# A change to a kernel

A Trainium2 kernel in Tile for eight cores. Each change is traced through the code before it is run; then its result is given, and at the end why.

## The inputs

From the reference program:

~~~python
D_MODEL = 1024
BATCH = 1
SEQ = 512
DEPTH = 1
CONV_WIDTH = D_MODEL // 2
CONV_KERNEL = 31
N_HEADS = 8
HEAD_DIM = 64
ATT_WIDTH = N_HEADS * HEAD_DIM
N_BRANCH = 2
D_FF = -(-8 * D_MODEL // (3 * 256)) * 256
IN_COLS = 2 * CONV_WIDTH + 3 * ATT_WIDTH + N_BRANCH * D_MODEL
Q_BLOCK = 128
EPS = 1e-6
FOX_HEADS = 8
FOX_WIDTH = FOX_HEADS * HEAD_DIM
DIFF_HEADS = 4
DIFF_QK_DIM = 64
DIFF_V_DIM = 2 * DIFF_QK_DIM
DIFF_WIDTH = DIFF_HEADS * DIFF_V_DIM
MIX_WIDTH = FOX_WIDTH + DIFF_WIDTH
D_FF_2 = ((8 * D_MODEL + 767) // 768) * 256
BLOCK_Q = 128
NEG_INF = -1e30
SPLIT_SIZES = (
    FOX_WIDTH,
    FOX_WIDTH,
    FOX_WIDTH,
    FOX_HEADS,
    2 * DIFF_HEADS * DIFF_QK_DIM,
    2 * DIFF_HEADS * DIFF_QK_DIM,
    DIFF_WIDTH,
)
IN_WIDTH = sum(SPLIT_SIZES)
_drawn_inputs = setup_float32
def setup_float32(seed=0):
    out = dict(first_inputs(seed))
    for name, value in second_inputs(seed + 1).items():
        if name != "x":
            out[name + "_2"] = value
    return out
def setup_float32(seed=0):
    import zlib
    import numpy as np
    out = dict(_drawn_inputs(seed))
    spreads = {}
    factors = {'pre_mix_g': 4.247,
     'post_mix_g': 4.002,
     'pre_ffn_g': 4.256,
     'post_ffn_g': 5.415,
     'conv_b': 4.513,
     'conv_ln_g': 7.31,
     'conv_ln_b': 7.859,
     'mix_norm_g_2': 4.346,
     'lambda_q1_2': 200.0,
     'lambda_k1_2': 4.554,
     'lambda_q2_2': 84.72,
     'lambda_k2_2': 23.272,
     'diff_norm_g_2': 24.225,
     'ffn_norm_g_2': 5.349,
     'final_norm_g_2': 23.182}
    for name, (base, spread) in spreads.items():
        noise = np.random.default_rng([zlib.crc32(name.encode()), seed]).standard_normal(out[name].shape)
        drawn = base * np.exp(spread * noise) if base else spread * noise
        out[name] = __import__('jax').numpy.asarray(drawn.astype(out[name].dtype))
    for name, factor in factors.items():
        out[name] = (out[name] * factor).astype(out[name].dtype)
    return out
def setup_inputs():
    return {k: jnp.asarray(v).astype(jnp.bfloat16) for k, v in setup_float32(0).items()}
~~~

## The kernel

This version passes the check below.

~~~python
import contextlib
import ml_dtypes
import numpy as np
from concourse import bass, mybir
BF = mybir.dt.bfloat16
H = mybir.dt.float16
F32 = mybir.dt.float32
A = mybir.ActivationFunctionType
OP = mybir.AluOpType
AX = mybir.AxisListType
G = [list(range(8))]
ALL = ("core_a", "core_b", "hbm")
EPS = 1e-6
NEG = -1e30
def input_shard_spec():
    return {
        "ada_w": (None, ALL, None),
        "c": (None, ALL),
        "conv_w": (None, None, ALL),
        "conv_b": (None, ALL),
        "w_ffn_out": (None, ALL, None),
        "b_forget_2": (None, ALL),
        "w_gate_2": (None, None, ALL),
        "w_up_2": (None, None, ALL),
        "w_down_2": (None, ALL, None),
    }
I32 = mybir.dt.int32
ET = mybir.EngineType
def _consts():
    b = ml_dtypes.bfloat16
    i = np.arange(128)
    up = lambda m: m.astype(np.float32)
    ident = np.eye(128, dtype=np.float32)
    ones = np.ones((128, 128), np.float32)
    negtri = -up(i[:, None] >= i[None, :])
    mask_s = np.where(i[:, None] >= i[None, :], NEG, 0.0)
    mask_q = np.where(i[None, :] > i[:, None], NEG, 0.0)
    id2 = 0.5 * up((i[:, None] % 64) == np.arange(64)[None, :])
    tri = up(i[:, None] <= i[None, :])
    cb = np.concatenate([negtri, -ones, mask_s, mask_q, tri, id2], 1).astype(b)
    t = np.arange(512, dtype=np.float64)
    kd = np.zeros((8, 2, 512), np.float16)
    for r in range(8):
        v = t * 2.0 ** (-2.0 * (r // 2 + 1))
        hi = v.astype(np.float16)
        kd[r, 0] = hi
        kd[r, 1] = v - hi.astype(np.float64)
    return ident.astype(b), cb, kd
def kernel(tc, ins, outs):
    nc = tc.nc
    out = outs[0]
    pid = nc.partition_id()
    id_np, cb_np, kd_np = _consts()
    id_d = nc.inline_tensor(id_np, name="c_id")
    cb_d = nc.inline_tensor(cb_np, name="c_cb")
    kd_d = nc.inline_tensor(kd_np, name="c_kd")
    order = {ET.PE, ET.Activation, ET.DVE, ET.Pool, ET.SP}
    with (
        tc.sbuf_pool(name="sb", bufs=1) as sb,
        tc.psum_pool(name="ps", bufs=8) as pp,
        contextlib.ExitStack() as region,
    ):
        region.enter_context(tc.manual_schedule(engines=order))
        V_, S_, P_, T_ = nc.vector, nc.scalar, nc.gpsimd, nc.tensor
        def T(name, shape, dt=BF, tag=None, bufs=1):
            return sb.tile(shape, dt, name=name, tag=tag or name, bufs=bufs)
        def bank(dt=F32):
            return pp.tile([128, 512 if dt == F32 else 1024], dt, tag="b", name="bank")
        def exch(pairs, **kw):
            with tc.collective(replica_groups=G, shared_outs=[o for o, _ in pairs], sems=len(pairs)) as cc:
                inc = [
                    cc.remote_dma_broadcast_einops(o, i, remote_sem=q, **kw) for q, (o, i) in zip(cc.sems, pairs)
                ]
                for q, n, (o, _) in zip(cc.sems, inc, pairs):
                    cc.wait_inc(q, n, acquire=[o])
        def lnexp():
            S_.preload_act_table_set("natural_log_exp_and_others")
        crow = T("crow", [1, 128])
        nc.sync.dma_start(out=crow[:], in_=ins["c"][0:1, :])
        ada = T("ada", [128, 6144], tag="ada")
        S_.dma_start(out=ada[:, 0:2048], in_=ins["ada_w"][0, :, 0:2048])
        ident = T("ident", [128, 128])
        nc.sync.dma_start(out=ident[:], in_=id_d[:, :])
        vecA = T("vecA", [64, 128])
        vecB = T("vecB", [64, 128])
        vo = {}
        def load_vecs(eng, tile, col, items):
            r0 = 0
            for name, rows in items:
                src = ins[name]
                d = tile[r0:r0 + rows, :]
                if name == "final_norm_g_2":
                    v = src[:].rearrange("(r c) -> r c", c=128)
                elif name in ("conv_ln_g", "conv_ln_b"):
                    v = src[0, :].rearrange("(r a p) -> a r p", r=8, a=4)
                    d = d.rearrange("a (r p) -> a r p", r=8)
                else:
                    v = src[0, :].rearrange("(r c) -> r c", c=128)
                eng.dma_start(out=d, in_=v)
                vo[name] = col + r0
                r0 += rows
        P_.memset(vecA[:], 0.0)
        xt = T("xt", [128, 4, 1024], tag="wo")
        xsrc = ins["x"][0].rearrange("(i p) d -> p i d", p=128)
        for i in range(4):
            (nc.sync if i % 2 else S_).dma_start(out=xt[:, i, :], in_=xsrc[:, i, :])
        load_vecs(P_, vecA, 0, [("ada_b", 48), ("pre_mix_g", 8)])
        w1 = T("w1", [128, 8, 320], tag="w1")
        w_in = ins["w_in"][0]
        src = w_in[:, 0:2560].rearrange("(k p) (j c) -> p k j c", p=128, j=5)
        for k in range(8):
            nc.sync.dma_start(
                out=w1[:, k, :].rearrange("p (j c) -> p j c", j=5), in_=src[:, k, :, bass.ds(pid * 64, 64)]
            )
        cwr = T("cwr", [33, 2, 64])
        P_.memset(cwr[:], 0.0)
        P_.memset(vecB[:], 0.0)
        for n, lo, hi in (("conv_w", 0, 31), ("conv_b", 32, 33)):
            src = ins[n][0] if n == "conv_w" else ins[n][0:1, :]
            P_.dma_start(out=cwr[lo:hi, :, :], in_=src.unsqueeze(1).to_broadcast([hi - lo, 2, 64]))
        wg1 = T("wg1", [128, 8, 256])
        cb = T("cb", [128, 704])
        nc.sync.dma_start(out=cb[:], in_=cb_d[:, :])
        for k in range(4):
            nc.sync.dma_start(
                out=wg1[:, 2 * k:2 * k + 2, :],
                in_=w_in[256 * k:256 * k + 256, 2560:4608].rearrange("(k p) c -> p k c", p=128)[
                    :, :, bass.ds(pid * 256, 256)
                ],
            )
        negtri, negones, mask_s, mask_q, tri = [cb[:, 128 * j:128 * j + 128] for j in range(5)]
        id2 = cb[:, 640:704]
        xs_tok = T("xs_tok", [64, 1024])
        nc.sync.dma_start(out=xs_tok[:], in_=ins["x"][0, bass.ds(pid * 64, 64), :])
        for j in range(8):
            lo = 2048 + 512 * j
            nc.sync.dma_start(out=ada[:, lo:lo + 512], in_=ins["ada_w"][0, :, lo:lo + 512])
        def rows(dst, src):
            for h in range(2):
                nc.sync.dma_start(out=dst[:, 512 * h:512 * h + 512], in_=src[:, 512 * h:512 * h + 512])
        wco = T("wco", [128, 4, 1024])
        wao = T("wao", [128, 4, 1024])
        for t, n in ((wco, "w_conv_out"), (wao, "w_att_out")):
            for a in range(4):
                src = ins[n][0].rearrange("(r a p) c -> a r p c", r=8, a=4)[a]
                for h in range(2):
                    z = slice(512 * h, 512 * h + 512)
                    nc.sync.dma_start(out=t[:, a, z], in_=src[:, :, z])
        wo = T("wo", [128, 8, 1024], tag="wo")
        for k in range(8):
            rows(wo[:, k, :], ins["w_o"][0, 128 * k:128 * k + 128, :])
        wf = T("wf", [128, 8, 2, 352])
        fsrc = ins["w_ffn_in"][0].rearrange("(k p) (j c) -> p k j c", p=128, j=2)
        for k in range(8):
            nc.sync.dma_start(out=wf[:, k, :, :], in_=fsrc[:, k, :, bass.ds(pid * 352, 352)])
        wd = T("wd", [128, 3, 1024], tag="wd")
        for m, q in enumerate((128, 128, 96)):
            rows(wd[0:q, m, :], ins["w_ffn_out"][0, 128 * m:128 * m + q, :])
        w2 = T("w2", [128, 8, 449], tag="w1")
        w_in2 = ins["w_in_2"][0].rearrange("(k p) c -> p k c", p=128)
        fj = w_in2[:, :, 0:1536].rearrange("p k (j c) -> p k j c", j=3)
        dj = w_in2[:, :, 1544:2568].rearrange("p k (j c) -> p k j c", j=2)
        for k in range(8):
            nc.sync.dma_start(
                out=w2[:, k, 0:192].rearrange("p (j c) -> p j c", j=3), in_=fj[:, k, :, bass.ds(pid * 64, 64)]
            )
            nc.sync.dma_start(
                out=w2[:, k, 193:321].rearrange("p (j c) -> p j c", j=2), in_=dj[:, k, :, bass.ds(pid * 64, 64)]
            )
        nc.sync.dma_start(out=w2[:, :, 192:193], in_=w_in2[:, :, 1536:1544][:, :, bass.ds(pid, 1)])
        nc.sync.dma_start(
            out=w2[:, :, 321:449], in_=w_in2[:, :, 2568:3080][:, :, bass.ds((pid // 2) * 128, 128)]
        )
        wo2 = T("wo2", [128, 8, 1024])
        for a in range(4):
            src = ins["w_out_2"][0, 0:512, :].rearrange("(r a p) c -> a r p c", r=8, a=4)[a]
            for h in range(2):
                z = slice(512 * h, 512 * h + 512)
                nc.sync.dma_start(out=wo2[:, a, z], in_=src[:, :, z])
        for a in range(4):
            rows(wo2[:, 4 + a, :], ins["w_out_2"][0, 512 + 128 * a:640 + 128 * a, :])
        wf2 = T("wf2", [128, 8, 2, 352], tag="ada")
        for k in range(8):
            for j, n in enumerate(("w_gate_2", "w_up_2")):
                nc.sync.dma_start(out=wf2[:, k, j, :], in_=ins[n][0, 128 * k:128 * k + 128, :])
        wd2 = T("wd2", [128, 3, 1024], tag="wd")
        for m, q in enumerate((128, 128, 96)):
            rows(wd2[0:q, m, :], ins["w_down_2"][0, 128 * m:128 * m + q, :])
        o1024 = T("o1024", [128, 128])
        o512 = T("o512", [128, 128])
        o128 = T("o128", [128, 128])
        ones = T("ones", [128, 128])
        zer = T("zer", [128, 512])
        V_.memset(zer[:], 0.0)
        V_.memset(ones[:], 1.0)
        epst = T("epst", [128, 1], F32)
        def warm(n):
            p = bank()
            for _ in range(n):
                T_.matmul(p[:], lhsT=zer[:, 0:128], rhs=zer[:], start=True, stop=True)
        warm(5)
        V_.memset(epst[:], EPS)
        V_.memset(o1024[:], 1.0 / 1024)
        V_.memset(o512[:], 1.0 / 512)
        V_.memset(o128[:], 1.0 / 128)
        lnexp()
        def rsqrt(dst, src, scale=1.0, bias=None):
            p = dst.shape[0]
            tmp = T("lnt", [128, 256], F32)
            t = tmp[0:p, 0:dst.shape[1]]
            S_.activation(out=t, in_=src, func=A.Ln, scale=scale, bias=epst[0:p, :] if bias is None else bias)
            S_.activation(out=dst, in_=t, func=A.Exp, scale=-0.5)
        U = T("U", [128, 560], H)
        P_.memset(U[:], 0.0)
        idh = T("idh", [128, 128], H)
        vT = T("vT", [128, 128], F32)
        pc_ = bank()
        T_.matmul(pc_[:, 0:1], lhsT=crow[:], rhs=ones[0:1, 0:1], start=True, stop=True)
        def V(name, n):
            return vT[:, vo[name]:vo[name] + n]
        ce = T("ce", [128, 2], F32)
        cact = T("cact", [128, 2])
        V_.tensor_scalar(out=ce[:, 0:1], in0=pc_[:, 0:1], scalar1=-1.0, scalar2=80.0, op0=OP.mult, op1=OP.min)
        S_.activation(out=ce[:, 0:1], in_=ce[:, 0:1], func=A.Exp)
        V_.tensor_scalar(out=ce[:, 0:1], in0=ce[:, 0:1], scalar1=1.0, scalar2=None, op0=OP.add)
        V_.reciprocal(ce[:, 0:1], ce[:, 0:1])
        V_.tensor_tensor(out=ce[:, 1:2], in0=ce[:, 0:1], in1=pc_[:, 0:1], op=OP.mult)
        V_.tensor_copy(cact[:, 0:1], ce[:, 1:2])
        V_.tensor_tensor(out=cact[:, 1:2], in0=ce[:, 1:2], in1=cact[:, 0:1], op=OP.subtract)
        V_.tensor_copy(idh[:], ident[:])
        modp = T("modp", [128, 48], F32)
        modr = [T("modr0", [128, 8, 16], F32), T("modr1", [128, 8, 32], F32)]
        mod = T("mod", [128, 48], F32)
        def ada_mm(n, lo, hi):
            p = bank()
            for m in range(lo, hi):
                T_.matmul(p[:, 2 * m:2 * m + 2], lhsT=ada[:, m * 128:(m + 1) * 128], rhs=cact[:], start=True, stop=True)
            V_.tensor_reduce(
                out=modp[:, lo:hi], in_=p[:, 2 * lo:2 * hi].rearrange("p (f t) -> p f t", t=2), axis=AX.X, op=OP.add
            )
            exch([(modr[n][:], modp[:, lo:hi])], repeat="R p f -> S p R f")
        def ada_fin(n, lo, hi):
            V_.tensor_reduce(
                out=mod[:, lo:hi], in_=modr[n][:].rearrange("p r f -> p f r"), axis=AX.X, op=OP.add
            )
            V_.tensor_tensor(out=mod[:, lo:hi], in0=mod[:, lo:hi], in1=V("ada_b", 48)[:, lo:hi], op=OP.add)
        ada_mm(0, 0, 16)
        sh1, sc1, ga1, sh2, sc2, ga2 = [mod[:, 8 * j:8 * j + 8] for j in range(6)]
        ss = T("ss", [128, 4, 2], F32)
        st = T("st", [128, 4], F32)
        rs = T("rs", [128, 4], F32)
        junk = T("junk", [128, 1024], tag="snd", bufs=4)
        dg = [T("dg%d" % i, [128, 128], H) for i in range(4)]
        warm_b = bank(BF)
        pcw = bank(BF)
        T_.transpose(pcw[:, 0:33], cwr[:].rearrange("p a b -> p (a b)"), ident[0:33, 0:33])
        warm(4)
        px = [bank() for _ in range(8)]
        def x_stat(i):
            S_.activation(out=junk[:, 0:512], in_=xt[:, i, 0:512], func=A.Square, accum_out=ss[:, i, 0:1])
            V_.tensor_tensor_reduce(
                out=junk[:, 512:1024], in0=xt[:, i, 512:1024], in1=xt[:, i, 512:1024], scale=1.0, scalar=0.0,
                op0=OP.mult, op1=OP.add, accum_out=ss[:, i, 1:2],
            )
            V_.tensor_tensor(out=st[:, i:i + 1], in0=ss[:, i, 0:1], in1=ss[:, i, 1:2], op=OP.add)
        def x_fin(i):
            rsqrt(rs[:, i:i + 1], st[:, i:i + 1], scale=1.0 / 1024)
            V_.tensor_scalar(out=dg[i][:], in0=idh[:], scalar1=rs[:, i:i + 1], scalar2=None, op0=OP.mult)
            for ft in range(8):
                T_.matmul(
                    px[ft][:, i * 128:(i + 1) * 128], lhsT=xt[:, i, ft * 128:(ft + 1) * 128], rhs=dg[i][:],
                    start=True, stop=True,
                )
        x_stat(0)
        x_stat(1)
        pv = warm_b
        T_.transpose(pv[:, 0:64], vecA[:], ident[0:64, 0:64])
        V_.tensor_copy(vT[:, 0:64], pv[:, 0:64])
        x_fin(0)
        x_stat(2)
        x_fin(1)
        x_stat(3)
        ada_fin(0, 0, 16)
        x_fin(2)
        x_fin(3)
        g1 = T("g1", [128, 8], F32)
        V_.scalar_tensor_tensor(out=g1[:], in0=sc1, scalar=1.0, in1=V("pre_mix_g", 8), op0=OP.add, op1=OP.mult)
        cwT = T("cwT", [128, 34], F32)
        V_.tensor_copy(cwT[:, 0:33], pcw[:, 0:33])
        wdg = T("wdg", [128, 8, 2, 64])
        P_.memset(wdg[64:128, 7, 1, :], 0.0)
        for h in range(2):
            for g in range(2):
                n = 8 - (h and g)
                P_.tensor_tensor(
                    out=wdg[64 * h:64 * h + 64, 0:n, g, :],
                    in0=id2[64 * h:64 * h + 64, :].unsqueeze(1).to_broadcast([64, n, 64]),
                    in1=cwT[64 * h:64 * h + 64, 16 * g + h:16 * g + h + 2 * n - 1:2].unsqueeze(2).to_broadcast(
                        [64, n, 64]
                    ),
                    op=OP.mult,
                )
        load_vecs(P_, vecB, 64, [
            ("post_mix_g", 8), ("pre_ffn_g", 8), ("post_ffn_g", 8), ("mix_norm_g_2", 8), ("ffn_norm_g_2", 8),
            ("conv_ln_g", 4), ("conv_ln_b", 4), ("diff_norm_g_2", 1), ("final_norm_g_2", 8),
        ])
        S_.preload_act_table_set("exp_and_others")
        hT = T("hT", [128, 8, 512], H, tag="h8", bufs=3)
        for ft in range(8):
            if ft % 2 == 0:
                S_.activation(
                    out=hT[:, ft, :], in_=px[ft][:], func=A.Identity, scale=g1[:, ft:ft + 1], bias=sh1[:, ft:ft + 1]
                )
            else:
                V_.tensor_scalar(
                    out=hT[:, ft, :], in0=px[ft][:], scalar1=g1[:, ft:ft + 1], scalar2=sh1[:, ft:ft + 1],
                    op0=OP.mult, op1=OP.add,
                )
        pu, pqk = bank(), bank()
        for k in range(8):
            for p, lo in ((pu, 0), (pqk, 128)):
                T_.matmul(p[:], lhsT=w1[:, k, lo:lo + 128], rhs=hT[:, k, :], start=(k == 0), stop=(k == 7))
        qT = T("qT", [64, 512], H)
        kT = T("kT", [64, 512], H)
        sg = T("sg", [64, 512], H)
        S_.activation(out=qT[:], in_=pqk[0:64, :], func=A.Copy, scale=0.125)
        V_.tensor_copy(kT[:], pqk[64:128, :])
        S_.activation(out=sg[:], in_=pu[64:128, :], func=A.Tanh, scale=0.5)
        S_.preload_act_table(A.Softplus)
        V_.scalar_tensor_tensor(out=U[0:64, 30:542], in0=sg[:], scalar=1.0, in1=pu[0:64, :], op0=OP.add, op1=OP.mult)
        V_.tensor_copy(U[64:128, 29:541], U[0:64, 30:542])
        pvv = bank()
        for j in range(4):
            for k in range(8):
                T_.matmul(
                    pvv[:, j * 64:(j + 1) * 64], lhsT=hT[:, k, j * 128:(j + 1) * 128], rhs=w1[:, k, 256:320],
                    start=(k == 0), stop=(k == 7),
                )
        zb = [None] * 4
        sp = [T("sp%d" % j, [128, 512], tag="sp", bufs=8) for j in range(4)]
        at = [T("at%d" % j, [128, 512], H, tag="sp", bufs=8) for j in range(4)]
        spl = [T("spl%d" % j, [128, 512], tag="rc", bufs=4) for j in range(4)]
        for j in (3, 2, 1, 0):
            zb[j] = bank()
            c0 = 128 * j
            T_.matmul(zb[j][:, c0:512], lhsT=kT[:, c0:c0 + 128], rhs=qT[:, c0:512], start=True, stop=False)
            T_.matmul(zb[j][:, c0:c0 + 128], lhsT=ident[:], rhs=mask_s, start=False, stop=True)
            sf32 = T("sf%d" % j, [128, 512], F32, tag="snd", bufs=4)
            S_.activation(out=sf32[:, c0:512], in_=zb[j][:, c0:512], func=A.Softplus)
            V_.tensor_copy(sp[j][:, c0:512], sf32[:, c0:512])
            V_.tensor_tensor(out=spl[j][:, c0:512], in0=sf32[:, c0:512], in1=sp[j][:, c0:512], op=OP.subtract)
        S_.preload_act_table_set("exp_and_others")
        pc, pc2 = bank(), pvv
        for m in range(8):
            lw = wdg[:, m, :, :].rearrange("p a b -> p (a b)")
            T_.matmul(pc[:], lhsT=lw, rhs=U[:, 2 * m:2 * m + 512], start=(m == 0), stop=(m == 7))
            T_.matmul(pc2[:, 256:272], lhsT=lw, rhs=U[:, 2 * m + 512:2 * m + 528], start=(m == 0), stop=(m == 7))
        vv = T("vv", [128, 4, 64], H)
        V_.tensor_copy(vv[:].rearrange("p a b -> p (a b)"), pvv[:, 0:256])
        su_ = T("su_", [64, 8, 64], H)
        cvb = T("cvb", [64, 512], F32, tag="snd", bufs=4)
        S_.activation(out=cvb[:, 0:496], in_=pc[64:128, 16:512], func=A.Identity, bias=cwT[64:128, 32:33])
        S_.activation(out=cvb[:, 496:512], in_=pc2[64:128, 256:272], func=A.Identity, bias=cwT[64:128, 32:33])
        V_.tensor_tensor(
            out=su_[:].rearrange("p s t -> p (s t)"), in0=pc[0:64, :], in1=cvb[:], op=OP.add
        )
        ru = T("ru", [128, 4, 64], H)
        exch([(ru[:], su_[:])], rearrange="R (a p) S f -> S (R p) a f", sizes={"a": 4})
        pxs = bank(BF)
        T_.transpose(pxs[:, 512:576], vecB[:], ident[0:64, 0:64])
        for ft in range(8):
            T_.transpose(pxs[:, ft * 64:ft * 64 + 64], xs_tok[:, ft * 128:(ft + 1) * 128], ident[0:64, 0:64])
        V_.tensor_copy(vT[:, 64:128], pxs[:, 512:576])
        hl = T("hl", [128, 8], F32)
        V_.tensor_scalar(out=hl[:, 0:8], in0=vT[:, vo["conv_ln_g"]:vo["conv_ln_g"] + 8], scalar1=0.5, scalar2=None, op0=OP.mult)
        for j in (3, 2, 1, 0):
            for i in range(3, j - 1, -1):
                for l, h in enumerate((spl, sp)):
                    T_.matmul(
                        zb[j][:, 128 * i:512], lhsT=negtri if i == j else negones, rhs=h[i][:, 128 * i:512],
                        start=False, stop=(i == j and l == 1), skip_group_check=True,
                    )
            S_.activation(out=at[j][:, 128 * j:512], in_=zb[j][:, 128 * j:512], func=A.Exp)
        sgate = T("sgate", [128, 8, 2, 64], H)
        rgate = T("rgate", [128, 8, 2, 64], H)
        def gate_mm(p, j, ks):
            for k in ks:
                T_.matmul(
                    p[:], lhsT=wg1[:, k, j * 128:(j + 1) * 128], rhs=hT[:, k, :], start=(k == 0), stop=(k == 7)
                )
        def gate_out(p, j):
            S_.activation(out=sgate[:, :, j, :], in_=p[:].rearrange("p (s t) -> p s t", s=8), func=A.Tanh, scale=0.5)
        def mean_of(p, src, w, nk):
            for k in range(nk):
                T_.matmul(p, lhsT=w[:], rhs=src[:, k, :], start=(k == 0), stop=(k == nk - 1))
        pg0, pg1 = bank(), bank()
        gate_mm(pg0, 0, range(4))
        po = bank()
        for j in range(4):
            T_.matmul(
                po[0:64, 128 * j:512], lhsT=vv[:, j, :], rhs=at[j][:, 128 * j:512], start=(j == 0), stop=(j == 3)
            )
        so = T("so", [64, 8, 64], H)
        V_.tensor_copy(so[:].rearrange("p s t -> p (s t)"), po[0:64, :])
        ro = T("ro", [128, 4, 64], H)
        exch([(ro[:], so[:])], rearrange="R (a p) S f -> S (R p) a f", sizes={"a": 4})
        pm = bank()
        mean_of(pm[:, 0:64], ru, o512, 4)
        uc = T("uc", [128, 4, 64], F32)
        V_.tensor_tensor(
            out=uc[:], in0=ru[:], in1=pm[:, 0:64].unsqueeze(1).to_broadcast([128, 4, 64]), op=OP.subtract
        )
        usq = T("usq", [128, 4, 64])
        S_.activation(out=usq[:], in_=uc[:], func=A.Square)
        xs = T("xs", [128, 8, 64], F32)
        S_.activation(out=xs[:].rearrange("p a b -> p (a b)"), in_=pxs[:, 0:512], func=A.Copy)
        gate_mm(pg0, 0, range(4, 8))
        pm2 = bank()
        mean_of(pm2[:, 0:64], usq, o512, 4)
        gate_out(pg0, 0)
        nx = T("nx", [128, 64], F32)
        ny = T("ny", [128, 64], I32)
        nt = T("nt", [128, 64], F32)
        nyf = ny[:].bitcast(F32)
        V_.tensor_scalar(out=nx[:], in0=pm2[:, 0:64], scalar1=EPS, scalar2=None, op0=OP.add)
        V_.tensor_scalar(
            out=ny[:], in0=nx[:].bitcast(I32), scalar1=-0.5, scalar2=1597463007.0, op0=OP.mult, op1=OP.add
        )
        for _ in range(2):
            V_.tensor_tensor(out=nt[:], in0=nyf, in1=nyf, op=OP.mult)
            V_.scalar_tensor_tensor(out=nt[:], in0=nt[:], scalar=-0.5, in1=nx[:], op0=OP.mult, op1=OP.mult)
            V_.scalar_tensor_tensor(out=nyf, in0=nt[:], scalar=1.5, in1=nyf, op0=OP.add, op1=OP.mult)
        V_.tensor_tensor(out=uc[:], in0=uc[:], in1=nyf.unsqueeze(1).to_broadcast([128, 4, 64]), op=OP.mult)
        gate_mm(pg1, 1, range(8))
        gate_out(pg1, 1)
        exch(
            [(rgate[:].rearrange("p s j t -> p s (j t)"), sgate[:].rearrange("p s j t -> p s (j t)"))],
            rearrange="R P S F -> S P R F",
        )
        wh = T("wh", [128, 4, 64], F32)
        th = T("th", [128, 4, 64], F32)
        us = T("us", [128, 4, 64], H)
        for a in range(4):
            V_.tensor_scalar(
                out=wh[:, a, :], in0=uc[:, a, :], scalar1=hl[:, a:a + 1], scalar2=hl[:, 4 + a:5 + a],
                op0=OP.mult, op1=OP.add,
            )
            S_.activation(
                out=th[:, a, :], in_=uc[:, a, :], func=A.Tanh, scale=hl[:, a:a + 1], bias=hl[:, 4 + a:5 + a]
            )
        lnexp()
        V_.scalar_tensor_tensor(out=us[:], in0=th[:], scalar=1.0, in1=wh[:], op0=OP.add, op1=OP.mult)
        def shard_mm(p, w, src, nk):
            for m in range(8):
                for k in range(nk):
                    T_.matmul(
                        p[:, m * 64:(m + 1) * 64], lhsT=w[:, k, m * 128:(m + 1) * 128], rhs=src(k),
                        start=(k == 0), stop=(k == nk - 1),
                    )
        pcv, pa = bank(), bank()
        shard_mm(pa, wao, lambda k: ro[:, k, :], 4)
        ada_mm(1, 16, 48)
        shard_mm(pcv, wco, lambda k: us[:, k, :], 4)
        m1 = T("m1", [128, 8, 64], F32, tag="snd", bufs=4)
        m2 = T("m2", [128, 8, 64], F32, tag="snd", bufs=4)
        mg = T("mg", [128, 8, 64], H)
        v3 = lambda p: p[:].rearrange("p (m t) -> p m t", m=8)
        V_.scalar_tensor_tensor(
            out=m1[:].rearrange("p m t -> p (m t)"), in0=rgate[:, 4:8].rearrange("p r j t -> p (r j t)"), scalar=1.0,
            in1=pa[:], op0=OP.add, op1=OP.mult,
        )
        V_.scalar_tensor_tensor(
            out=m2[:].rearrange("p m t -> p (m t)"), in0=rgate[:, 0:4].rearrange("p r j t -> p (r j t)"), scalar=1.0,
            in1=pcv[:], op0=OP.add, op1=OP.mult,
        )
        V_.tensor_tensor(out=mg[:], in0=m1[:], in1=m2[:], op=OP.add)
        py = bank()
        shard_mm(py, wo, lambda k: mg[:, k, :], 8)
        ada_fin(1, 16, 48)
        gg1 = T("gg1", [128, 8], F32)
        V_.scalar_tensor_tensor(out=gg1[:], in0=ga1, scalar=0.5, in1=V("post_mix_g", 8), op0=OP.mult, op1=OP.mult)
        gg2 = T("gg2", [128, 8], F32)
        V_.tensor_tensor(out=gg2[:], in0=ga2, in1=V("post_ffn_g", 8), op=OP.mult)
        g2 = T("g2", [128, 8], F32)
        V_.scalar_tensor_tensor(out=g2[:], in0=sc2, scalar=1.0, in1=V("pre_ffn_g", 8), op0=OP.add, op1=OP.mult)
        sh2h = T("sh2h", [128, 8], H)
        V_.tensor_copy(sh2h[:], sh2)
        cnt = [0]
        def rstd_of(src, half=1.0, w0=7):
            cnt[0] += 1
            n = cnt[0]
            sq = T("sq%d" % n, [128, 8, 64], tag="sq", bufs=2)
            S_.activation(out=sq[:], in_=src, func=A.Square, scale=half)
            p = bank()
            warm(2)
            mean_of(p[:, 0:64], sq, o1024, 8)
            warm(w0)
            r = T("rr%d" % n, [128, 64], H, tag="rr", bufs=2)
            rsqrt(r[:], p[:, 0:64])
            return r[:].unsqueeze(1).to_broadcast([128, 8, 64])
        def bc(v):
            return v.unsqueeze(2).to_broadcast([128, 8, 64])
        def residual(p, gg, xin, name, half=1.0):
            y3 = v3(p)
            xo = T(name, [128, 8, 64], F32, tag="xres", bufs=4)
            if gg is None:
                V_.tensor_tensor(out=xo[:], in0=y3, in1=xin[:], op=OP.add)
                return xo
            yg = T(name + "g", [128, 8, 64], H, tag="yg")
            r = rstd_of(y3, half)
            V_.tensor_tensor(out=yg[:], in0=y3, in1=bc(gg), op=OP.mult)
            V_.tensor_tensor(out=yg[:], in0=yg[:], in1=r, op=OP.mult)
            V_.tensor_tensor(out=xo[:], in0=yg[:], in1=xin[:], op=OP.add)
            return xo
        def norm_gather(xin, g, name, w0=9):
            cuts = ((0, 2), (2, 4), (4, 8))
            hs = [T(name + "h%d" % q, [128, hi - lo, 64], H, tag="hsh%d" % q, bufs=2) for q, (lo, hi) in enumerate(cuts)]
            ha = T(name, [128, 8, 512], H, tag="h8", bufs=3)
            xg = T(name + "x", [128, 8, 64], H, tag="yg")
            r = rstd_of(xin[:], 1.0, w0)
            V_.tensor_tensor(out=xg[:], in0=xin[:], in1=bc(g), op=OP.mult)
            for q, (lo, hi) in enumerate(cuts):
                V_.tensor_tensor(out=hs[q][:], in0=xg[:, lo:hi, :], in1=r[:, lo:hi, :], op=OP.mult)
            exch([(ha[:, lo:hi, :], hs[q][:]) for q, (lo, hi) in enumerate(cuts)], repeat="R p k t -> S p k (R t)")
            return ha
        MS = (128, 128, 96)
        def ffn(ha, wi, wdn, name, sh=None):
            if sh is not None:
                pb = bank()
                for m in range(3):
                    for j in range(2):
                        c = 2 * m + j
                        for k in range(8):
                            T_.matmul(
                                pb[0:MS[m], c:c + 1], lhsT=wi[:, k, j, 128 * m:128 * m + MS[m]], rhs=sh[:, k:k + 1],
                                start=(k == 0), stop=(k == 7),
                            )
                bt = T(name + "bt", [128, 6], F32)
                V_.tensor_copy(bt[:, 0:4], pb[:, 0:4])
                V_.tensor_copy(bt[0:96, 4:6], pb[0:96, 4:6])
                warm(3)
            pg = [bank() for _ in range(6)]
            def up(m, j, k):
                T_.matmul(
                    pg[2 * m + j][0:MS[m], :], lhsT=wi[:, k, j, 128 * m:128 * m + MS[m]], rhs=ha[:, k, :],
                    start=(k == 0), stop=(k == 7),
                )
            for k in range(4):
                for m in range(3):
                    for j in range(2):
                        up(m, j, k)
            S_.preload_act_table(A.Silu)
            z = [T(name + "z%d" % m, [128, 512], H, tag="z%d" % m) for m in range(3)]
            for m in range(3):
                q = MS[m]
                for j in range(2):
                    for k in range(4, 8):
                        up(m, j, k)
                zs = T(name + "zs%d" % m, [128, 512], H, tag="zs", bufs=2)
                if sh is None:
                    S_.activation(out=zs[0:q, :], in_=pg[2 * m][0:q, :], func=A.Silu)
                    V_.tensor_tensor(out=z[m][0:q, :], in0=pg[2 * m + 1][0:q, :], in1=zs[0:q, :], op=OP.mult)
                else:
                    S_.activation(out=zs[0:q, :], in_=pg[2 * m][0:q, :], func=A.Silu, bias=bt[0:q, 2 * m:2 * m + 1])
                    V_.scalar_tensor_tensor(
                        out=z[m][0:q, :], in0=pg[2 * m + 1][0:q, :], scalar=bt[0:q, 2 * m + 1:2 * m + 2],
                        in1=zs[0:q, :], op0=OP.add, op1=OP.mult,
                    )
            lnexp()
            cuts = ((0, 2), (2, 4), (4, 6), (6, 7), (7, 8))
            snd = [
                T(name + "snd%d" % q, [128, 8, hi - lo, 64], H, tag="snd" if q < 4 else "snd4", bufs=4 if q < 4 else 1)
                for q, (lo, hi) in enumerate(cuts)
            ]
            rcv = [
                T(name + "rcv%d" % q, [128, 8, 64 * (hi - lo)], H, tag="rc" if q < 4 else "rc4", bufs=4 if q < 4 else 1)
                for q, (lo, hi) in enumerate(cuts)
            ]
            def down(p, ft, m):
                q = MS[m]
                T_.matmul(
                    p[:], lhsT=wdn[0:q, m, 128 * ft:128 * ft + 128], rhs=z[m][0:q, :], start=(m == 0), stop=(m == 2)
                )
            pd = [bank(), bank()]
            for m in range(3):
                for h in range(2):
                    down(pd[h], h, m)
            for ft in range(2, 8):
                pd.append(bank())
                for m in range(3):
                    down(pd[ft], ft, m)
            for ft in range(8):
                c, (lo, _) = [(c, z_) for c, z_ in enumerate(cuts) if z_[0] <= ft < z_[1]][0]
                if ft % 2 == 0:
                    S_.activation(out=snd[c][:, :, ft - lo, :], in_=v3(pd[ft]), func=A.Copy)
                else:
                    V_.tensor_copy(snd[c][:, :, ft - lo, :], v3(pd[ft]))
            exch(
                [(rcv[c][:], snd[c][:].rearrange("p s f t -> p s (f t)")) for c in range(5)],
                rearrange="R P S F -> S P R F",
            )
            p = bank()
            for c, (lo, hi) in enumerate(cuts):
                for r in range(8):
                    T_.matmul(
                        p[:, 64 * lo:64 * hi], lhsT=ident[:], rhs=rcv[c][:, r, :], start=(r == 0), stop=(r == 7)
                    )
            return p
        x1 = residual(py, gg1[:], xs, "x1", 0.5)
        h2a = norm_gather(x1, g2[:], "h2a", 5)
        lamv = T("lamv", [1, 4, 64])
        for j, n in enumerate(("lambda_q1_2", "lambda_k1_2", "lambda_q2_2", "lambda_k2_2")):
            P_.dma_start(out=lamv[:, j, :], in_=ins[n][0:1, :])
        bfr = T("bfr", [128, 1])
        P_.dma_start(out=bfr[:], in_=ins["b_forget_2"][0:1, 0:1].to_broadcast([128, 1]))
        kaf = T("kaf", [67, 512], H)
        qaf = T("qaf", [67, 512], H)
        kad = T("kad", [66, 512], H)
        qad = T("qad", [66, 512], H)
        P_.dma_start(out=kad[64:66, :], in_=kd_d[bass.ds(pid, 1), :, :].rearrange("o a b -> (o a) b"))
        P_.memset(qaf[64:67, :], 1.0)
        P_.memset(qad[64:66, :], 1.0)
        cf = T("cf", [128, 256], F32)
        P_.tensor_copy(cf[:, 0:128], tri)
        P_.memset(cf[:, 128:256], 1.0)
        py = ffn(h2a, wf, wd, "f1", sh2h)
        lp = T("lp", [1, 2, 64], F32)
        V_.tensor_tensor(out=lp[:], in0=lamv[:, 0:4:2, :], in1=lamv[:, 1:4:2, :], op=OP.mult)
        le = T("le", [1, 2], F32)
        V_.tensor_reduce(out=le[:], in_=lp[:], axis=AX.X, op=OP.add)
        S_.activation(out=le[:], in_=le[:], func=A.Exp)
        lam = T("lam", [1, 2], F32)
        V_.scalar_tensor_tensor(
            out=lam[:, 0:1], in0=le[:, 0:1], scalar=0.2, in1=le[:, 1:2], op0=OP.add, op1=OP.subtract
        )
        lsc = T("lsc", [1, 4], F32)
        V_.tensor_scalar(out=lam[:, 1:2], in0=lam[:, 0:1], scalar1=-1.0, scalar2=None, op0=OP.mult)
        V_.scalar_tensor_tensor(
            out=lsc[:, 0:1], in0=lam[:, 0:1], scalar=1.0, in1=lam[:, 1:2], op0=OP.max, op1=OP.max
        )
        V_.reciprocal(lsc[:, 0:1], lsc[:, 0:1])
        V_.tensor_tensor(out=lsc[:, 1:2], in0=lsc[:, 0:1], in1=lam[:, 0:1], op=OP.mult)
        V_.scalar_tensor_tensor(
            out=lsc[:, 2:3], in0=lsc[:, 0:1], scalar=EPS, in1=lsc[:, 0:1], op0=OP.mult, op1=OP.mult
        )
        nbf = T("nbf", [128, 1], F32)
        V_.tensor_scalar(out=nbf[:], in0=bfr[:], scalar1=-1.0, scalar2=None, op0=OP.mult)
        x2 = residual(py, gg2[:], x1, "x2")
        h3a = norm_gather(x2, V("mix_norm_g_2", 8), "h3a")
        region.close()
        region.enter_context(tc.manual_schedule(engines={ET.Pool, ET.SP}))
        tokw = lambda k, j: h3a[:, k, 128 * j:128 * j + 128]
        pl = bank()
        T_.matmul(pl[:, 0:3], lhsT=cf[0:1, 128:256], rhs=lsc[:, 0:3], start=True, stop=True)
        lsb = T("lsb", [128, 3], F32)
        V_.tensor_copy(lsb[:], pl[:, 0:3])
        dgn = T("dgn", [128, 1], F32)
        V_.tensor_scalar(out=dgn[:], in0=V("diff_norm_g_2", 1), scalar1=0.8, scalar2=None, op0=OP.mult)
        pqd, pqf, pfv = bank(), bank(), bank()
        def qk_mm(p, lo, ks):
            for k in ks:
                T_.matmul(p[:], lhsT=w2[:, k, lo:lo + 128], rhs=h3a[:, k, :], start=(k == 0), stop=(k == 7))
        qk_mm(pqd, 193, range(4))
        qk_mm(pqf, 0, range(4))
        for j in range(4):
            for k in range(8):
                T_.matmul(
                    pfv[:, j * 65:(j + 1) * 65], lhsT=tokw(k, j), rhs=w2[:, k, 128:193], start=(k == 0), stop=(k == 7)
                )
        pf3 = pfv[:, 0:260].rearrange("p (j c) -> p j c", j=4)
        fy = T("fy", [128, 4], F32)
        V_.tensor_scalar(out=fy[:], in0=pf3[:, :, 64], scalar1=-1.0, scalar2=nbf[:, 0:1], op0=OP.mult, op1=OP.add)
        fa = T("fa", [128, 4], F32)
        V_.scalar_tensor_tensor(out=fa[:], in0=fy[:], scalar=-1.0, in1=fy[:], op0=OP.mult, op1=OP.min)
        S_.activation(out=fa[:], in_=fa[:], func=A.Exp)
        S_.activation(out=fa[:], in_=fa[:], func=A.Ln, bias=1.0)
        fs = T("fs", [128, 4], F32)
        V_.scalar_tensor_tensor(out=fs[:], in0=fy[:], scalar=0.0, in1=fa[:], op0=OP.max, op1=OP.add)
        va = T("va", [128, 4, 64], H)
        V_.tensor_copy(va[:], pf3[:, :, 0:64])
        qk_mm(pqd, 193, range(4, 8))
        S_.activation(out=qad[0:64, :], in_=pqd[0:64, :], func=A.Copy, scale=0.125)
        V_.tensor_copy(kad[0:64, :], pqd[64:128, :])
        qk_mm(pqf, 0, range(4, 8))
        S_.activation(out=qaf[0:64, :], in_=pqf[0:64, :], func=A.Copy, scale=0.125)
        V_.tensor_copy(kaf[0:64, :], pqf[64:128, :])
        pcs = bank()
        T_.matmul(pcs[:, 0:4], lhsT=cf[:, 0:128], rhs=fs[:], start=True, stop=False)
        for j in range(1, 4):
            T_.matmul(pcs[:, j:4], lhsT=cf[:, 128:256], rhs=fs[:, 0:4 - j], start=False, stop=(j == 3))
        cs3 = T("cs3", [128, 4, 3], H)
        rem = T("rem", [128, 4], F32)
        V_.tensor_copy(cs3[:, :, 0], pcs[:, 0:4])
        V_.tensor_tensor(out=rem[:], in0=pcs[:, 0:4], in1=cs3[:, :, 0], op=OP.subtract)
        V_.tensor_copy(cs3[:, :, 1], rem[:])
        V_.tensor_tensor(out=cs3[:, :, 2], in0=rem[:], in1=cs3[:, :, 1], op=OP.subtract)
        def scores(i, qa, ka, K, nm, l, e):
            n = 128 * (i + 1)
            p = bank()
            T_.matmul(p[:, 0:n], lhsT=qa[0:K, 128 * i:n], rhs=ka[0:K, 0:n], start=True, stop=False)
            T_.matmul(p[:, 128 * i:n], lhsT=ident[:], rhs=mask_q, start=False, stop=True)
            V_.tensor_reduce(out=nm[:, i:i + 1], in_=p[:, 0:n], axis=AX.X, op=OP.max, negate=True)
            S_.activation(
                out=e[i][:, 0:n], in_=p[:, 0:n], func=A.Exp, bias=nm[:, i:i + 1], accum_out=l[:, i:i + 1]
            )
        def head_tiles(name):
            nm = T(name + "nm", [128, 4], F32)
            l = T(name + "l", [128, 4], F32)
            e = [T(name + "e%d" % i, [128, 512], H, tag="sp", bufs=8) for i in range(4)]
            d = T(name + "d", [128, 4, 128], H)
            return nm, l, e, d
        def transp(i, e, act):
            p = bank(H)
            for j in range(i + 1):
                T_.transpose(p[:, 128 * j:128 * j + 128], e[i][:, 128 * j:128 * j + 128], idh[:])
            t = T("pt", [128, 512], H, tag="rc", bufs=4)
            n = 128 * (i + 1)
            if act:
                S_.activation(out=t[:, 0:n], in_=p[:, 0:n], func=A.Copy)
            else:
                V_.tensor_copy(t[:, 0:n], p[:, 0:n])
            return t
        def inv_l(l, d):
            V_.reciprocal(l[:], l[:])
            P_.tensor_tensor(
                out=d[:], in0=idh[:].unsqueeze(1).to_broadcast([128, 4, 128]),
                in1=l[:].unsqueeze(2).to_broadcast([128, 4, 128]), op=OP.mult,
            )
        def bcast_l(d, name, q):
            p = bank()
            T_.matmul(p[:], lhsT=ones[:], rhs=d[:].rearrange("p a b -> p (a b)"), start=True, stop=True)
            t = T(name + "rl", [128, 512], F32, tag="snd", bufs=4)
            S_.activation(out=t[0:q, :], in_=p[0:q, :], func=A.Copy)
            return t
        def pv_mm(po, w, t, i):
            for j in range(i + 1):
                T_.matmul(
                    po[:, 128 * i:128 * i + 128], lhsT=w(j), rhs=t[:, 128 * j:128 * j + 128],
                    start=(j == 0), stop=(j == i),
                )
        nmd, ld, ed, dd = head_tiles("d")
        nmf, lf, ef, df = head_tiles("f")
        scores(0, qad, kad, 66, nmd, ld, ed)
        scores(1, qad, kad, 66, nmd, ld, ed)
        pr = bank()
        for j in range(4):
            T_.matmul(pr[64:67, 128 * j:128 * j + 128], lhsT=cs3[:, j, :], rhs=idh[:], start=True, stop=True)
        S_.activation(out=kaf[64:67, :], in_=pr[64:67, :], func=A.Copy)
        scores(2, qad, kad, 66, nmd, ld, ed)
        scores(3, qad, kad, 66, nmd, ld, ed)
        pdv = bank()
        def dv_mm(j):
            for k in range(8):
                T_.matmul(
                    pdv[:, j * 128:(j + 1) * 128], lhsT=tokw(k, j), rhs=w2[:, k, 321:449], start=(k == 0), stop=(k == 7)
                )
        dv_mm(0)
        td = [transp(0, ed, True), transp(1, ed, False)]
        scores(0, qaf, kaf, 67, nmf, lf, ef)
        scores(1, qaf, kaf, 67, nmf, lf, ef)
        dv_mm(1)
        dv_mm(2)
        inv_l(ld, dd)
        td.append(transp(2, ed, False))
        scores(2, qaf, kaf, 67, nmf, lf, ef)
        td.append(transp(3, ed, True))
        scores(3, qaf, kaf, 67, nmf, lf, ef)
        dv_mm(3)
        dv = T("dv", [128, 4, 128], H)
        S_.activation(out=dv[:].rearrange("p a b -> p (a b)"), in_=pdv[:], func=A.Copy)
        rld = bcast_l(dd, "d", 128)
        pod = bank()
        for i in range(4):
            pv_mm(pod, lambda j: dv[:, j, :], td[i], i)
        sd = T("sd", [128, 8, 64], H)
        V_.tensor_tensor(out=sd[:].rearrange("p s t -> p (s t)"), in0=pod[:], in1=rld[:], op=OP.mult)
        rd = T("rd", [128, 8, 64], H)
        exch([(rd[:], sd[:])], rearrange="R P S F -> S P R F")
        tf = [transp(0, ef, True), transp(1, ef, False)]
        inv_l(lf, df)
        tf += [transp(2, ef, False), transp(3, ef, True)]
        rlf = bcast_l(df, "f", 64)
        pof = bank()
        for i in range(4):
            pv_mm(pof[0:64], lambda j: va[:, j, :], tf[i], i)
        sf = T("sf", [64, 8, 64], H)
        V_.tensor_tensor(out=sf[:].rearrange("p s t -> p (s t)"), in0=pof[0:64, :], in1=rlf[0:64, :], op=OP.mult)
        rf = T("rf", [128, 4, 64], H)
        exch([(rf[:], sf[:])], rearrange="R (a p) S f -> S (R p) a f", sizes={"a": 4})
        region.close()
        region.enter_context(tc.manual_schedule(engines=order))
        dt_ = T("dt_", [128, 4, 64], F32, tag="th")
        do_ = T("do_", [128, 4, 64], F32, tag="wh")
        V_.tensor_scalar(out=dt_[:], in0=rd[:, 1:8:2, :], scalar1=lsb[:, 1:2], scalar2=None, op0=OP.mult)
        V_.scalar_tensor_tensor(
            out=do_[:], in0=rd[:, 0:8:2, :], scalar=lsb[:, 0:1], in1=dt_[:], op0=OP.mult, op1=OP.subtract
        )
        dsq = T("dsq", [128, 256])
        S_.activation(out=dsq[:], in_=do_[:].rearrange("p a b -> p (a b)"), func=A.Square)
        pds = bank()
        T_.matmul(pds[:, 0:256], lhsT=o128[:], rhs=dsq[:], start=True, stop=True)
        dr = T("dr", [128, 256], F32)
        rsqrt(dr[:], pds[:, 0:256], bias=lsb[:, 2:3])
        dn = T("dn", [128, 4, 64], H)
        V_.scalar_tensor_tensor(
            out=dn[:].rearrange("p a b -> p (a b)"), in0=do_[:].rearrange("p a b -> p (a b)"), scalar=dgn[:, 0:1],
            in1=dr[:], op0=OP.mult, op1=OP.mult,
        )
        pyd, pyf = bank(), bank()
        shard_mm(pyd, wo2[:, 4:8, :], lambda k: dn[:, k, :], 4)
        x3d = residual(pyd, None, x2, "x3d")
        shard_mm(pyf, wo2, lambda k: rf[:, k, :], 4)
        x3 = residual(pyf, None, x3d, "x3")
        h4a = norm_gather(x3, V("ffn_norm_g_2", 8), "h4a")
        py = ffn(h4a, wf2, wd2, "f2")
        x4 = residual(py, None, x3, "x4")
        sq = T("sq9", [128, 8, 64], tag="sq", bufs=2)
        S_.activation(out=sq[:], in_=x4[:], func=A.Square)
        xg = [T("x5g%d" % q, [128, 8, 64], H, tag="yg") for q in range(1)][0]
        V_.tensor_tensor(out=xg[:], in0=x4[:], in1=bc(V("final_norm_g_2", 8)), op=OP.mult)
        prc = bank()
        for h in range(2):
            for k in range(8):
                T_.matmul(
                    prc[64 * h:64 * h + 64, 0:1], lhsT=sq[:, k, :], rhs=o1024[:, 0:1], start=(k == 0), stop=(k == 7)
                )
        rc = T("rc_", [128, 1], F32)
        rsqrt(rc[:], prc[:, 0:1])
        ot = [T("ot%d" % q, [128, 256]) for q in range(2)]
        oa = [T("oa%d" % q, [128, 8, 256], tag="wo" if q else "ada") for q in range(2)]
        pts = [bank(H) for q in range(2)]
        for q in range(2):
            for h in range(2):
                for k in range(2):
                    T_.transpose(pts[q][64 * h:64 * h + 64, 128 * k:128 * k + 128], xg[:, 4 * h + 2 * q + k, :], idh[:])
        V_.tensor_scalar(out=ot[0][:], in0=pts[0][:, 0:256], scalar1=rc[:, 0:1], scalar2=None, op0=OP.mult)
        S_.activation(out=ot[1][:], in_=pts[1][:, 0:256], func=A.Copy, scale=rc[:, 0:1])
        exch([(oa[q][:], ot[q][:]) for q in range(2)], repeat="R p f -> S p R f")
        od = out[0].rearrange("(r t) (h q c) -> h q t r c", t=64, h=2, q=2)
        for q in range(2):
            for h in range(2):
                (S_ if h else nc.sync).dma_start(out=od[h, q], in_=oa[q][64 * h:64 * h + 64, :, :])
~~~

## The check

Each version is built for the chip and then run in the instruction-level simulator with its race detector on. The run must end, and the outputs must be finite and agree with the reference within bounds. A version can fail by a data race, a semaphore race, a deadlock, NaN or inf, wrong values, a read of memory that it has not written, or a refusal by the build. The simulator fills memory that was never written with NaN and refuses most reads of bytes that still belong to an earlier tile. Tile gives a tile its slot at its first write; tiles of one tag take their slots in the order in which the code first writes them, while other ready work may be reordered; a deadlock over slots is found when the kernel is built.

## Change 1, to the kernel above

~~~diff
--- before.py
+++ after.py
@@ -99,12 +99,12 @@
                 eng.dma_start(out=d, in_=v)
                 vo[name] = col + r0
                 r0 += rows
-        P_.memset(vecA[:], 0.0)
+        V_.memset(vecA[:], 0.0)
+        load_vecs(nc.sync, vecA, 0, [("ada_b", 48), ("pre_mix_g", 8)])
         xt = T("xt", [128, 4, 1024], tag="wo")
         xsrc = ins["x"][0].rearrange("(i p) d -> p i d", p=128)
         for i in range(4):
             (nc.sync if i % 2 else S_).dma_start(out=xt[:, i, :], in_=xsrc[:, i, :])
-        load_vecs(P_, vecA, 0, [("ada_b", 48), ("pre_mix_g", 8)])
         w1 = T("w1", [128, 8, 320], tag="w1")
         w_in = ins["w_in"][0]
         src = w_in[:, 0:2560].rearrange("(k p) (j c) -> p k j c", p=128, j=5)
@@ -216,6 +216,7 @@
         vT = T("vT", [128, 128], F32)
         pc_ = bank()
         T_.matmul(pc_[:, 0:1], lhsT=crow[:], rhs=ones[0:1, 0:1], start=True, stop=True)
+        warm(4)
         def V(name, n):
             return vT[:, vo[name]:vo[name] + n]
         ce = T("ce", [128, 2], F32)
@@ -251,10 +252,10 @@
         rs = T("rs", [128, 4], F32)
         junk = T("junk", [128, 1024], tag="snd", bufs=4)
         dg = [T("dg%d" % i, [128, 128], H) for i in range(4)]
-        warm_b = bank(BF)
-        pcw = bank(BF)
-        T_.transpose(pcw[:, 0:33], cwr[:].rearrange("p a b -> p (a b)"), ident[0:33, 0:33])
         warm(4)
+        pva = bank(BF)
+        T_.transpose(pva[:, 64:128], vecA[:], ident[0:64, 0:64])
+        V_.tensor_copy(vT[:, 0:64], pva[:, 64:128])
         px = [bank() for _ in range(8)]
         def x_stat(i):
             S_.activation(out=junk[:, 0:512], in_=xt[:, i, 0:512], func=A.Square, accum_out=ss[:, i, 0:1])
@@ -273,9 +274,6 @@
                 )
         x_stat(0)
         x_stat(1)
-        pv = warm_b
-        T_.transpose(pv[:, 0:64], vecA[:], ident[0:64, 0:64])
-        V_.tensor_copy(vT[:, 0:64], pv[:, 0:64])
         x_fin(0)
         x_stat(2)
         x_fin(1)
@@ -285,7 +283,22 @@
         x_fin(3)
         g1 = T("g1", [128, 8], F32)
         V_.scalar_tensor_tensor(out=g1[:], in0=sc1, scalar=1.0, in1=V("pre_mix_g", 8), op0=OP.add, op1=OP.mult)
+        S_.preload_act_table_set("exp_and_others")
+        hT = T("hT", [128, 8, 512], H, tag="h8", bufs=3)
+        for ft in range(8):
+            if ft % 2 == 0:
+                S_.activation(
+                    out=hT[:, ft, :], in_=px[ft][:], func=A.Identity, scale=g1[:, ft:ft + 1], bias=sh1[:, ft:ft + 1]
+                )
+            else:
+                V_.tensor_scalar(
+                    out=hT[:, ft, :], in0=px[ft][:], scalar1=g1[:, ft:ft + 1], scalar2=sh1[:, ft:ft + 1],
+                    op0=OP.mult, op1=OP.add,
+                )
+        pu, pqk = bank(), bank()
         cwT = T("cwT", [128, 34], F32)
+        pcw = bank(BF)
+        T_.transpose(pcw[:, 0:33], cwr[:].rearrange("p a b -> p (a b)"), ident[0:33, 0:33])
         V_.tensor_copy(cwT[:, 0:33], pcw[:, 0:33])
         wdg = T("wdg", [128, 8, 2, 64])
         P_.memset(wdg[64:128, 7, 1, :], 0.0)
@@ -304,19 +317,6 @@
             ("post_mix_g", 8), ("pre_ffn_g", 8), ("post_ffn_g", 8), ("mix_norm_g_2", 8), ("ffn_norm_g_2", 8),
             ("conv_ln_g", 4), ("conv_ln_b", 4), ("diff_norm_g_2", 1), ("final_norm_g_2", 8),
         ])
-        S_.preload_act_table_set("exp_and_others")
-        hT = T("hT", [128, 8, 512], H, tag="h8", bufs=3)
-        for ft in range(8):
-            if ft % 2 == 0:
-                S_.activation(
-                    out=hT[:, ft, :], in_=px[ft][:], func=A.Identity, scale=g1[:, ft:ft + 1], bias=sh1[:, ft:ft + 1]
-                )
-            else:
-                V_.tensor_scalar(
-                    out=hT[:, ft, :], in0=px[ft][:], scalar1=g1[:, ft:ft + 1], scalar2=sh1[:, ft:ft + 1],
-                    op0=OP.mult, op1=OP.add,
-                )
-        pu, pqk = bank(), bank()
         for k in range(8):
             for p, lo in ((pu, 0), (pqk, 128)):
                 T_.matmul(p[:], lhsT=w1[:, k, lo:lo + 128], rhs=hT[:, k, :], start=(k == 0), stop=(k == 7))
@@ -787,8 +787,6 @@
         V_.tensor_tensor(out=sf[:].rearrange("p s t -> p (s t)"), in0=pof[0:64, :], in1=rlf[0:64, :], op=OP.mult)
         rf = T("rf", [128, 4, 64], H)
         exch([(rf[:], sf[:])], rearrange="R (a p) S f -> S (R p) a f", sizes={"a": 4})
-        region.close()
-        region.enter_context(tc.manual_schedule(engines=order))
         dt_ = T("dt_", [128, 4, 64], F32, tag="th")
         do_ = T("do_", [128, 4, 64], F32, tag="wh")
         V_.tensor_scalar(out=dt_[:], in0=rd[:, 1:8:2, :], scalar1=lsb[:, 1:2], scalar2=None, op0=OP.mult)
@@ -810,6 +808,8 @@
         shard_mm(pyd, wo2[:, 4:8, :], lambda k: dn[:, k, :], 4)
         x3d = residual(pyd, None, x2, "x3d")
         shard_mm(pyf, wo2, lambda k: rf[:, k, :], 4)
+        region.close()
+        region.enter_context(tc.manual_schedule(engines=order))
         x3 = residual(pyf, None, x3d, "x3")
         h4a = norm_gather(x3, V("ffn_norm_g_2", 8), "h4a")
         py = ffn(h4a, wf2, wd2, "f2")
~~~

### Trace

1. Hunks in order.
 (a) `vecA` memset moves from Pool to DVE. Its two loads move from the Pool queue to SP, ahead of the `xt` loads.
 (b) `warm(4)` is added after the `pc_` matmul, taking one more bank of tag "b".
 (c) `warm_b` and the early `pcw` go. `pva` receives the `vecA` transpose in columns 64:128, copied to `vT[:, 0:64]` before `x_stat(0)`.
 (d) The old `pv` transpose and copy go.
 (e) The `hT` loop moves ahead of the `cwT`/`wdg` block, and the `pcw` transpose now follows that loop.
 (f) The old `hT` loop goes.
 (g, h) The switch back to `order` moves from before `dt_` to after `shard_mm(pyf, ...)`.

2. Hunk (a). Does the SP load meet the memset or land short? `V_` is bound at the top of the region, before this line. The memset covers [64,128]. The loads write rows 0:48 and 48:56, leaving 56:64 zero. They overlap the memset, so Tile orders them through its tracked WAW dependency and semaphores. `vo["ada_b"]=0` and `vo["pre_mix_g"]=48` are set as before. Source and tile are both bf16, so no cast is asked of an HWDGE queue. SP waits briefly on a DVE memset that depends on nothing, so no cycle forms.

3. Hunk (c), operands. `pva` is [128,1024] bf16, one 2 KiB bank. The transpose of [64,128] gives [128,64] at byte 128: an even count on a 4-byte boundary. The Trainium skill's PSUM page says a 2-byte transpose writes slot pairs as whole words, and here every pair is an aligned word. The read covers exactly columns 64:128. `ident` comes from an earlier SP load. `vT[:, 0:64]` is thus written before `ada_fin(0, 0, 16)` reads `V("ada_b", 48)` and before `g1` reads columns 48:56.

4. Banks at `x_fin(0)`. It first-writes `px[0]`..`px[7]`, all eight slots. What still holds one?
 - `pc_` ends at the DVE multiply into `ce[:, 1:2]`.
 - The warm tiles end at their last matmul.
 - The `ada_mm` bank ends at the reduce into `modp`.
 - `pva` ends at its DVE copy, issued before `x_stat(0)`.
 None of these DVE reads waits on a px matmul, so PE obtains the eighth slot. `dg[0]`..`dg[3]` are separate tiles, so DVE never needs PE to return one.

5. Hunk (e). Can `pcw` find a slot with eight px live? Its transpose follows `x_fin(3)` in PE order. `px[0]` is released by ACT writing `hT[:, 0, :]`, which needs `g1` and `sh1`, hence the mod exchange, sent before any px work. Neither read needs `pcw`. DVE meets the odd trips 1, 3, 5, 7 first and the `cwT` copy afterwards; those trips need only px data and scalars. `pcw` then takes a returned slot, and `pu` and `pqk` take the next ones. Although `pu, pqk = bank(), bank()` is written earlier, the slot is given at first write, so the order is pcw, pu, pqk, matching PE order.

6. `pcw` has 33 columns, an odd count. By the page cited in step 3, the half-word at column 33 becomes zero. Only `pcw[:, 0:33]` is read, so this is harmless. `cwT` is indexed up to 16+14=30 in `wdg` and 32 for the bias, all written.

7. Pool chain: `wdg` multiplies now wait for a later `cwT`, and the `vecB` loads and `ru` exchange stand behind them. `cwT` needs the mod exchange, which stands ahead on Pool, so nothing before it depends on `wdg`. The first reader of `wdg` is the `pc` group, after `pu`/`pqk`. `vecB` is transposed into `pxs` later still. No loop closes.

8. Hunks (g, h): PE, ACT and DVE work from `dt_` through `shard_mm(pyf)` may be reordered. Could a `start` in `pyd` split another group of that bank? A `first_mm` clears the bank's bits on the quadrants it writes, here all of them, so interleaved groups would lose sums. `dn` comes from one instruction and `rf` from one exchange, so all 32 matmuls of each call become ready together. Tile gives TensorE pairs in one bank queue order, so groups m=0, m=3 and m=7 stay whole, k=0..3 each.

9. Tags there: `dt_` and `do_` reuse "th" and "wh", whose last reader is `us`, long before. "lnt" has its Ln write and Exp read tracked. "xres" has four slots for x1, x2, x3d, x3; x4 reuses x1, dead after x2. Banks pds, pyd, pyf follow pof in write order. `dt_` waiting on `rd` cannot block its sender, since every core's `sd` precedes that exchange. A DVE read of `pyd` while PE fills `pyf` touches different banks. `pyf` stays live across the region switch, and its dependency on `residual` is tracked.

10. Weighing: no place leads to a failure. The riskiest access is the `pcw` first write with all banks held by px; the ACT read of `px[0]` into `hT` closes it. Second is reordering in the widened scheduled region, closed by queue order within a bank. The forecast is that the version passes.

Verdict before the run: it passes the check (chance of passing: 88 in 100).

### Result

The version passed the check.

## Why change 1 passed

A near version deadlocked:

~~~text
concourse.bass_interp.DeadlockException: Deadlock detected!
Tile bank_357 (needed by I-375, InstMatmult from kernel.py::273) is waiting for a slot of tag 'b' of pool 'ps' (bufs=8); all of that tag's slots are held by bank_347, bank_350, bank_351, bank_352, bank_353, bank_354, bank_355, bank_356.
Tile wo_174 (needed by I-175, InstDMACopy from kernel.py::140) is waiting for a slot of tag 'wo' (without tag= or offset=, a tile's tag is its name) of pool 'sb' (bufs=1); all of that tag's slots are held by xt_120.
If the tiles on a line above must be live at the same time, raise bufs= for their tag or give some of them another tag.
[cut]
~~~

From that version to this one (the hunks that bear on the fault; one other is left out):

~~~diff
--- before.py
+++ after.py
@@ -254,10 +254,8 @@
         dg = [T("dg%d" % i, [128, 128], H) for i in range(4)]
         warm(4)
-        pcw = bank(BF)
-        T_.transpose(pcw[:, 64:128], vecA[:], ident[0:64, 0:64])
-        V_.tensor_copy(vT[:, 0:64], pcw[:, 64:128])
+        pva = bank(BF)
+        T_.transpose(pva[:, 64:128], vecA[:], ident[0:64, 0:64])
+        V_.tensor_copy(vT[:, 0:64], pva[:, 64:128])
         px = [bank() for _ in range(8)]
-        def late_cw():
-            T_.transpose(pcw[:, 0:33], cwr[:].rearrange("p a b -> p (a b)"), ident[0:33, 0:33])
         def x_stat(i):
             S_.activation(out=junk[:, 0:512], in_=xt[:, i, 0:512], func=A.Square, accum_out=ss[:, i, 0:1])
@@ -286,6 +284,20 @@
         g1 = T("g1", [128, 8], F32)
         V_.scalar_tensor_tensor(out=g1[:], in0=sc1, scalar=1.0, in1=V("pre_mix_g", 8), op0=OP.add, op1=OP.mult)
+        S_.preload_act_table_set("exp_and_others")
+        hT = T("hT", [128, 8, 512], H, tag="h8", bufs=3)
+        for ft in range(8):
+            if ft % 2 == 0:
+                S_.activation(
+                    out=hT[:, ft, :], in_=px[ft][:], func=A.Identity, scale=g1[:, ft:ft + 1], bias=sh1[:, ft:ft + 1]
+                )
+            else:
+                V_.tensor_scalar(
+                    out=hT[:, ft, :], in0=px[ft][:], scalar1=g1[:, ft:ft + 1], scalar2=sh1[:, ft:ft + 1],
+                    op0=OP.mult, op1=OP.add,
+                )
+        pu, pqk = bank(), bank()
         cwT = T("cwT", [128, 34], F32)
-        late_cw()
+        pcw = bank(BF)
+        T_.transpose(pcw[:, 0:33], cwr[:].rearrange("p a b -> p (a b)"), ident[0:33, 0:33])
         V_.tensor_copy(cwT[:, 0:33], pcw[:, 0:33])
         wdg = T("wdg", [128, 8, 2, 64])
~~~

The place most easily broken is the PSUM budget at `x_fin(0)`. Tag "b" has 8 slots and `px` takes all eight, so no other bank may depend on PE work queued behind `px[7]`'s first write.

In the near version `pcw` took the `vecA` transpose before `px`, while `late_cw()` wrote it again after `x_fin(3)`. `pcw` and seven `px` banks filled the tag. PE stopped at the first matmul into `px[7]`, and the transpose needed before `pcw` could be released stood behind that matmul. The message fits: bank_350 to bank_356 are likely `px[0]` to `px[6]`, bank_347 `pcw`, and bank_357 `px[7]`. The second line, `wo` waiting for `xt`, likely follows, since the stopped matmuls read `xt`.

Here `pva` is finished by `V_.tensor_copy(vT[:, 0:64], pva[:, 64:128])` before `x_stat(0)`, and the later `pcw = bank(BF)` is a separate tile, able to take a slot returned by the `hT` reads.

The original kernel also held `pcw` across `px`, but its only PE write came first. DVE could reach the `cwT` copy with no PE work queued behind the first write of `px[7]`: the `pv` transpose it also needs stands before `x_fin(0)`. The rule comes from the code and the message: the tiles that hold a tag's slots must not all need, for their release, work queued behind the waiting write.

The trace in hindsight. The forecast was right. Step 4 decided it: `pva` ends at its DVE copy, "issued before `x_stat(0)`", so all eight `px` banks can be had. Step 5 closed the later `pcw`, with the slot order `pcw`, `pu`, `pqk`. 

The recounts agree: wdg's top index is 16+14=30, each `shard_mm` call there has 8×4=32 matmuls, and "xres" serves five tiles in four slots. Step 8 rested partly on a guess: the printed code does not show that the scheduler keeps each bank's accumulation groups whole. The pass settles that for the simulated schedule only; nothing on a chip was run.

To carry over. When a change keeps one PSUM tile across a burst that takes every slot of its tag, check whether that tile's release needs an instruction queued on the same engine behind the burst; if so, split the tile.
